# A change to a kernel

A Trainium2 kernel in Tile. Each change is traced through the code before it is run; then its result is given, and at the end why.

## The inputs

From the reference program:

~~~python
D_MODEL = 1024
BATCH = 1
SEQ = 512
DEPTH = 2
D_MIX = D_MODEL
LRU_WIDTH = D_MIX // 2
LRU_BLOCKS = 8
LRU_BLOCK = LRU_WIDTH // LRU_BLOCKS
LRU_CONV = 4
LRU_C = 8.0
RET_HEADS = 4
RET_WIDTH = D_MIX // 4
RET_HEAD_DIM = RET_WIDTH // RET_HEADS
RET_CHUNK = 128
ROPE_BASE = 10000.0
HG_HEADS = 4
HG_WIDTH = D_MIX // 4
HG_HEAD_DIM = HG_WIDTH // HG_HEADS
HG_CHUNK = 64
IN_SPLITS = [LRU_WIDTH, LRU_WIDTH] + [RET_WIDTH] * 4 + [HG_WIDTH] * 4
IN_COLS = sum(IN_SPLITS)
D_FF = ((8 * D_MODEL // 3 + 255) // 256) * 256
FFN_CONV = 3
NORM_EPS = 1e-6
kernel_name = "hymba_style_rglru_retention_hgrn2_convffn"
_drawn_inputs = setup_inputs
def setup_inputs(seed: int = 0) -> dict:
    key = jax.random.key(seed)
    ks = jax.random.split(key, 24)
    f32 = jnp.float32
    nrm = lambda k, shape, s: jax.random.normal(k, shape, f32) * s
    u = jax.random.uniform(ks[9], (DEPTH, LRU_WIDTH), f32, 0.9, 0.999)
    a0 = u ** (1.0 / LRU_C)
    lam = jnp.log(a0) - jnp.log1p(-a0)
    return {
        "x": nrm(ks[0], (BATCH, SEQ, D_MODEL), 1.0),
        "norm1_w": 1.0 + nrm(ks[1], (DEPTH, D_MODEL), 0.02),
        "w_in": nrm(ks[2], (DEPTH, D_MODEL, IN_COLS), D_MODEL ** -0.5),
        "lru_conv_w": nrm(ks[3], (DEPTH, LRU_CONV, LRU_WIDTH), LRU_CONV ** -0.5),
        "lru_conv_b": nrm(ks[4], (DEPTH, LRU_WIDTH), 0.01),
        "lru_wa": nrm(ks[5], (DEPTH, LRU_BLOCKS, LRU_BLOCK, LRU_BLOCK), LRU_BLOCK ** -0.5),
        "lru_ba": nrm(ks[6], (DEPTH, LRU_WIDTH), 0.01),
        "lru_wx": nrm(ks[7], (DEPTH, LRU_BLOCKS, LRU_BLOCK, LRU_BLOCK), LRU_BLOCK ** -0.5),
        "lru_bx": nrm(ks[8], (DEPTH, LRU_WIDTH), 0.01),
        "lru_lambda": lam,
        "ret_norm_w": 1.0 + nrm(ks[10], (DEPTH, RET_WIDTH), 0.02),
        "hg_lower_bounds": nrm(ks[11], (DEPTH, HG_WIDTH), 0.5),
        "hg_norm_w": 1.0 + nrm(ks[12], (DEPTH, HG_WIDTH), 0.02),
        "w_out": nrm(ks[13], (DEPTH, D_MIX, D_MODEL), D_MIX ** -0.5),
        "norm2_w": 1.0 + nrm(ks[14], (DEPTH, D_MODEL), 0.02),
        "ffn_w_up": nrm(ks[15], (DEPTH, D_MODEL, 2 * D_FF), D_MODEL ** -0.5),
        "ffn_conv_w": nrm(ks[16], (DEPTH, FFN_CONV, 2 * D_FF), FFN_CONV ** -0.5),
        "ffn_conv_b": nrm(ks[17], (DEPTH, 2 * D_FF), 0.01),
        "ffn_w_down": nrm(ks[18], (DEPTH, D_FF, D_MODEL), D_FF ** -0.5),
        "final_norm_w": 1.0 + nrm(ks[19], (D_MODEL,), 0.02),
    }
def setup_inputs(seed=0):
    import zlib
    import numpy as np
    out = dict(_drawn_inputs(seed))
    spreads = {}
    factors = {'lru_ba': 64.0,
     'lru_bx': 64.0,
     'ret_norm_w': 6.514,
     'hg_lower_bounds': 2.922,
     'hg_norm_w': 6.799,
     'norm2_w': 2.776,
     'ffn_conv_b': 5.553,
     'final_norm_w': 8.037,
     'lru_conv_b': 4.355}
    for name, (base, spread) in spreads.items():
        noise = np.random.default_rng([zlib.crc32(name.encode()), seed]).standard_normal(out[name].shape)
        drawn = base * np.exp(spread * noise) if base else spread * noise
        out[name] = __import__('jax').numpy.asarray(drawn.astype(out[name].dtype))
    for name, factor in factors.items():
        out[name] = (out[name] * factor).astype(out[name].dtype)
    return out
~~~

## The kernel

This version passes the check below. Parts that the changes do not touch are left out, as marked.

~~~python
from contextlib import ExitStack
import concourse.bass as bass
import concourse.tile as tile
from concourse import mybir
from concourse._compat import with_exitstack
F32 = mybir.dt.float32
F32R = mybir.dt.float32r
U8 = mybir.dt.uint8
I32 = mybir.dt.int32
AF = mybir.ActivationFunctionType
ALU = mybir.AluOpType
PSUM = bass.MemoryType.PSUM
S = 512
D = 1024
DEPTH = 2
KD = D // 128
NC = S // 128
NU = 22
GROUPS = [6, 6, 6, 4]
LEVELS = [1, 2, 4, 8, 16, 32, 64]
EPS = 1e-6
NRAW = 3
NMM = 4
# ... lines 24 to 31 left out
for _n, _w in (
    ("n1", 8), ("n2", 8), ("lcw", 16), ("lcb", 4), ("lba", 4), ("lbx", 4), ("lam", 4),
    ("rnw", 2), ("hnw", 2), ("lb", 2), ("fcw", 132), ("fcb", 44),
):
    PCOLS[_n] = _o
    _o += _w
PL = _o
CCOLS = {}
# ... lines 40 to 46 stand in the diff
CW = _o
MW = CCOLS["mask"][1] + 128
CSMALL = CCOLS["cos"][0]
WCOL = {"lx": 0, "lg": 512, "hg": 2816, "rg": 1792}
# ... lines 51 to 62 stand in the diff
YORDER = [6, 7, 4, 5, 0, 1, 2, 3]
class Flow:
    def __init__(self):
        self.now = 0.0
        self.mark = 0.0
        self.last = None
        self.free = {}
        self.dma = 0.0
        self.chains = []
        self.count = 0
    def spawn(self, gen, delay=0.0):
        self.chains.append([self.now + delay, self.count, None, gen])
        self.count += 1
    def later(self, delay, fn):
# ... lines 77 to 80 left out
        self.spawn(gen(), delay)
    def op(self, eng, cost):
        t = max(self.mark if eng != self.last else self.now, self.free.get(eng, 0.0)) + cost
        if eng == self.last:
            t += 0.12
        self.free[eng] = t
        self.last = eng
        self.mark = max(self.mark, t + HOP)
    def pe(self, cost):
        self.now += cost
        self.mark = max(self.mark, self.now + HOP)
    def load(self, nbytes):
        self.dma = max(self.dma, self.now + 1.6) + nbytes / 358e3
        return self.dma + 0.3
    def step(self):
        while True:
            ready = [c for c in self.chains if c[0] <= self.now and (c[2] is None or c[2]())]
# ... lines 98 to 100 left out
            self.mark, self.last = self.now, None
# ... lines 102 to 106 left out
            if callable(w):
                c[2] = w
                c[0] = self.now
            else:
                c[2] = None
                c[0] = self.mark if w is None else self.now + w
    def advance(self):
        t = [c[0] for c in self.chains if c[0] > self.now]
        assert t, "nothing to wait for"
        self.now = min(t)
    def run(self, main):
        for w in main:
# ... lines 119 to 123 left out
            self.mark, self.last = self.now, None
# ... lines 125 to 128 left out
class Timed:
# ... lines 130 to 132 left out
    def __getattr__(self, op):
        fn = getattr(self.eng, op)
        def call(*args, **kw):
            n = 1
            for d in (args[0] if args else kw["out"]).shape[1:]:
                n *= d
            ptr = any(hasattr(kw.get(a), "shape") for a in ("scale", "bias", "scalar1", "scalar"))
            if self.name == "A":
                c = 0.1 + n * 0.83e-3 + (0.1 if ptr else 0.0)
                t = self.TABLE.get(str(kw["func"]).split(".")[-1])
                if t and t != self.table:
# ... lines 144 to 150 stand in the diff
            return fn(*args, **kw)
        return call
class Slots:
    def __init__(self, n):
        self.n = n
    def free(self):
        return self.n > 0
    def take(self):
        if not self.n:
            yield self.free
        while not self.n:
            yield self.free
        self.n -= 1
    def give(self):
        self.n += 1
@with_exitstack
def kernel_body(ctx, tc, x_in, win, wout, wup, wdn, lruw, params, consts, out):
# ... lines 168 to 174 stand in the diff
    rawp = ctx.enter_context(tc.tile_pool(name="raw", bufs=NRAW))
    wp = ctx.enter_context(tc.tile_pool(name="wp", bufs=4))
    mm_ps = ctx.enter_context(tc.tile_pool(name="mm", bufs=NMM, space=PSUM))
    sm_ps = ctx.enter_context(tc.tile_pool(name="sm", bufs=8 - NMM, space=PSUM))
    ctx.enter_context(tc.manual_schedule())
    fl = Flow()
    T = nc.tensor
    V, A, G = Timed(fl, "V", nc.vector), Timed(fl, "A", nc.scalar), Timed(fl, "G", nc.gpsimd)
    mm = Slots(NMM)
    sm = Slots(8 - NMM)
# ... lines 185 to 188 left out
    msk = const.tile([128, len(LEVELS) - 1, 32], U8, name="msk")
    lamc = const.tile([128, DEPTH, 4, 3], F32, name="lamc")
    lbc = const.tile([128, DEPTH, 2, 2], F32, name="lbc")
    const.tile([128, 32], F32, name="pad")
    rpool.tile([128, 32], F32, name="pad")
    hmean = const.tile([128, 128], F32R, name="hmean")
    ones = const.tile([128, 128], F32R, name="ones")
    eps = const.tile([128, 1], F32, name="eps")
    x = [xpool.tile([128, S], F32, name=f"x{k}") for k in range(KD)]
    def cc(name):
# ... lines 199 to 205 stand in the diff
        return prm[:, o:o + n]
    starts = [sum(GROUPS[:i]) for i in range(len(GROUPS))]
    UPS = [[t for u in range(starts[g], starts[g] + GROUPS[g]) for t in (u, u + NU)] for g in range(len(GROUPS))]
    FFN = [("u", 0), ("u", 1), ("d", 0), ("u", 2), ("d", 1), ("u", 3), ("d", 2), ("d", 3)]
    wlist = []
    for l in range(DEPTH):
        wlist += [win[l, i] for i in range(len(WIN))]
        wlist += [wout[l, m] for m in range(KD)]
        for kind, g in FFN:
            if kind == "u":
# ... lines 216 to 224 left out
    def fetch():
        i = pos["raw"]
        if i < NW:
            pos["raw"] += 1
            w = wlist[i].shape[1]
            etas[i] = fl.load(128 * 4 * w)
# ... lines 231 to 236 left out
    def split_w(i):
        if i not in raws:
            yield lambda: i in raws
        if etas[i] > fl.now:
            yield etas[i] - fl.now
        raw = raws.pop(i)
        w = wlist[i].shape[1]
# ... lines 244 to 249 left out
        A.activation(out=wh[:, 0:w], in_=raw[:, 0:w], func=AF.Copy)
        yield None
        V.tensor_tensor(out=wl[:, 0:w], in0=raw[:, 0:w], in1=wh[:, 0:w].bitcast(F32), op=ALU.subtract)
        fetch()
        ready[i] = (wh, wl)
    def next_w(ahead=2):
        i = pos["use"]
        pos["use"] += 1
        while pos["prep"] < NW and pos["prep"] <= i + ahead and (pos["prep"] < HELD or i >= HELD - 2):
            fl.spawn(prep())
            fl.step()
# ... lines 261 to 263 left out
    def mm3(ps, ah, al, bh, bl, start, stop, cost=0.648):
# ... lines 265 to 267 left out
        fl.pe(cost)
    def small(cost, **kw):
        T.matmul(**kw)
        fl.pe(cost)
    def psum(shape, name):
        yield from sm.take()
        return sm_ps.tile(shape, F32, name=name, tag="sm")
    def drop(slots):
        fl.later(fl.mark - fl.now, slots.give)
    def rsqrt_cols(pool, ps, shape, name, bufs=1, out=None):
        v = pool.tile(shape, F32, name=f"{name}_v", bufs=bufs)
        r = pool.tile(shape, F32, name=f"{name}_rc", bufs=bufs)
        t = pool.tile(shape, F32, name=f"{name}_nt", bufs=bufs)
        V.tensor_scalar(out=v, in0=ps, scalar1=EPS, scalar2=None, op0=ALU.add)
        V.tensor_scalar(out=r.bitcast(I32), in0=v.bitcast(I32), scalar1=1, scalar2=None,
                        op0=ALU.logical_shift_right)
        V.tensor_scalar(out=r.bitcast(I32), in0=r.bitcast(I32), scalar1=-1, scalar2=0x5F3759DF,
                        op0=ALU.mult, op1=ALU.add)
        for i in range(3):
            V.tensor_tensor(out=t, in0=r, in1=r, op=ALU.mult)
            V.scalar_tensor_tensor(out=t, in0=t, scalar=-0.5, in1=v, op0=ALU.mult, op1=ALU.mult)
            if i == 2 and out is not None:
                t, r = (a.unsqueeze(len(shape)).to_broadcast(shape + [out.shape[-1]]) for a in (t, r))
# ... lines 291 to 293 left out
    def rsqrt_wide(sq, r, tile_of, weights, name):
        h, lo = tile_of(F32R, 0), tile_of(F32R, 1)
        A.activation(out=h, in_=sq, func=AF.Copy)
        yield None
        V.tensor_tensor(out=lo, in0=sq, in1=h.bitcast(F32), op=ALU.subtract)
        yield None
        ps = yield from psum([128, S], name)
        small(0.216, out=ps, lhsT=weights, rhs=h, start=True, stop=False)
        small(0.216, out=ps, lhsT=weights, rhs=lo, start=False, stop=True)
        yield None
        A.activation(out=r, in_=ps, func=AF.Ln, bias=eps)
        yield None
        A.activation(out=r, in_=r, func=AF.Exp, scale=-0.5)
        yield None
        t = sq
        A.activation(out=t, in_=r, func=AF.Square)
        yield None
        V.scalar_tensor_tensor(out=t, in0=ps, scalar=EPS, in1=t, op0=ALU.add, op1=ALU.mult)
        drop(sm)
        V.scalar_tensor_tensor(out=r, in0=t, scalar=-3.0, in1=r, op0=ALU.add, op1=ALU.mult)
# ... lines 314 to 319 left out
        n.nw, n.h, n.lo, n.sq, n.rb = nw, {}, {}, 0, None
# ... lines 321 to 326 left out
        A.activation(out=h, in_=x[k], func=AF.Copy, scale=n.nw(k))
        yield None
        V.scalar_tensor_tensor(out=lo, in0=x[k], scalar=n.nw(k), in1=h.bitcast(F32),
                               op0=ALU.mult, op1=ALU.subtract)
# ... lines 331 to 333 left out
    def square_x(n, k):
# ... lines 335 to 338 left out
        else:
            sq = rpool.tile([128, S], F32, name="sq", bufs=3)
# ... lines 341 to 350 left out
            yield from rsqrt_wide(n.ssq, v, lambda t, i: rpool.tile([128, S], t, name="sq", bufs=3), ones, "rms_ps")
            n.rb = v
            return
        ps = yield from psum([128, NC], "rms_ps")
# ... lines 355 to 361 left out
        ps = yield from psum([128, S], "rms_rps")
# ... lines 363 to 366 left out
        A.activation(out=rb, in_=ps, func=AF.Copy)
# ... lines 368 to 407 left out
        V.tensor_tensor(out=mx, in0=p0, in1=p1, op=ALU.max)
        ex = tp.tile([128, 2, 2], F32, name="sm_e")
        V.tensor_tensor(out=ex[:, 0, :], in0=p0, in1=mx, op=ALU.subtract)
        V.tensor_tensor(out=ex[:, 1, :], in0=p1, in1=mx, op=ALU.subtract)
        A.activation(out=ex, in_=ex, func=AF.Exp)
        V.tensor_tensor(out=mx, in0=ex[:, 0, :], in1=ex[:, 1, :], op=ALU.add)
        V.reciprocal(out=mx, in_=mx)
        for l in range(DEPTH):
            V.tensor_tensor(out=ex[:, l, :], in0=ex[:, l, :], in1=mx, op=ALU.mult)
        V.tensor_tensor(out=ex[:, 1, :], in0=ex[:, 0, :], in1=ex[:, 1, :], op=ALU.add)
# ... lines 418 to 454 left out
    def mixers(l, n):
        ms = ExitStack()
        mp = ms.enter_context(tc.tile_pool(name=f"mix{l}", bufs=1, reuse_waits="tile"))
        ps_of, evt = {}, set()
        y = {}
        sqs = Slots(2)
        def has(key):
            return lambda: key in evt
        def evac(key):
            yield lambda: key in ps_of and n.rb is not None
            yield from ev.take()
            t = mp.tile([128, S], F32, name="ev", bufs=NEV)
            V.tensor_tensor(out=t, in0=ps_of.pop(key), in1=n.rb, op=ALU.mult)
            drop(mm)
            yield None
            return t
        def evac_v(key):
            yield lambda: key in ps_of and n.rb is not None
            v = mp.tile([128, NC, 256], F32, name="v", bufs=2)
            for b, ps in enumerate(ps_of.pop(key)):
                for i in range(2):
                    c = 2 * b + i
                    A.activation(out=v[:, c, :], in_=ps[:, i, :], func=AF.Copy, scale=n.rc[:, c:c + 1])
                drop(mm)
                yield None
            return v
        hns = Slots(1)
        def head_norm(src, on, key):
            yield from hns.take()
            sq = mp.tile([128, S], F32, name="lr_a", bufs=4)
            v = mp.tile([128, S], F32, name="lr_a", bufs=4)
            def tile_of(t, i):
                return mp.tile([128, S], t, name=("hn_h", "hn_l")[i])
            A.activation(out=sq, in_=src, func=AF.Square)
            yield None
            yield from rsqrt_wide(sq, v, tile_of, hmean, "hn_ps")
            V.scalar_tensor_tensor(out=src, in0=src, scalar=-0.5, in1=v, op0=ALU.mult, op1=ALU.mult)
            drop(hns)
            on[key] = src
            evt.add(("on", key))
        def head_norm_cols(src, on, key):
            yield from sqs.take()
            sq = mp.tile([128, S], F32, name="sq", bufs=2)
            A.activation(out=sq, in_=src, func=AF.Square)
            yield None
            ps = yield from psum([128, NC, 2], "hn_ps")
            for c in range(NC):
                small(0.21, out=ps[:, c, :], lhsT=sq[:, c * 128:(c + 1) * 128], rhs=hm2)
            drop(sqs)
            yield None
            hx = low.tile([128, NC, 2, 64], F32, name="hc_x")
            rsqrt_cols(mp, ps, [128, NC, 2], "hc", bufs=2, out=hx)
            drop(sm)
            yield None
            ps = yield from psum([128, S], "hn_rps")
            for c in range(NC):
                small(0.22, out=ps[:, c * 128:(c + 1) * 128],
                      lhsT=hx[:, c].rearrange("p h n -> p (h n)"), rhs=ident)
            yield None
            V.tensor_tensor(out=src, in0=src, in1=ps, op=ALU.mult)
            drop(sm)
            on[key] = src
            evt.add(("on", key))
        def split_y(src, k):
            i = YORDER.index(k)
            yield has(("xfree", i))
            h = xwpool.tile([128, S], F32R, name=f"xh{i}")
            lo = xwpool.tile([128, S], F32R, name=f"xl{i}")
            A.activation(out=h, in_=src, func=AF.Copy)
# ... lines 524 to 527 left out
        def gated(key, on, okey, nw, k):
            g = yield from evac(key)
            yield from sqs.take()
            sg = mp.tile([128, S], F32, name="sq", bufs=2)
            A.activation(out=sg, in_=g, func=AF.Sigmoid)
            yield None
            G.tensor_tensor(out=g, in0=g, in1=sg, op=ALU.mult)
            drop(sqs)
            yield None
            yield has(("on", okey))
            V.scalar_tensor_tensor(out=on[okey], in0=on[okey], scalar=nw, in1=g, op0=ALU.mult, op1=ALU.mult)
            drop(ev)
            yield None
            yield from split_y(on[okey], k)
        def key_rows(src, fill):
            ps = yield from psum([128, NC - 1, 128], "k_tps")
            for c in range(NC - 1):
                T.transpose(ps[:, c, :], src[:, c * 128:(c + 1) * 128], ident)
                fl.pe(0.11)
            yield None
            kr = mp.tile([128, NC - 1, 128], F32, name="k_rows", bufs=2)
            fill(kr, ps)
# ... lines 550 to 556 stand in the diff
            yield None
            sv = low.tile([128, NC - 1, 128], F32, name="r_sv")
            V.scalar_tensor_tensor(out=sv, in0=ps, scalar=64.0,
                                   in1=hmean.bitcast(F32).unsqueeze(1).to_broadcast([128, NC - 1, 128]),
                                   op0=ALU.mult, op1=ALU.mult)
            for c in range(1, NC - 1):
                V.scalar_tensor_tensor(out=sv[:, c, :], in0=sv[:, c - 1, :], scalar=dec(c), in1=sv[:, c, :],
                                       op0=ALU.mult, op1=ALU.add)
# ... lines 565 to 598 stand in the diff
                    d0 = (2 * ft + h) * 64
                    small(0.13, out=ops[64 * h:64 * h + 64, cs], lhsT=v[:, c, d0:d0 + 64], rhs=sc(c, h),
                          start=False, stop=False, skip_group_check=True)
# ... lines 602 to 721 stand in the diff
                V.scalar_tensor_tensor(out=xc[:, d:], in0=xr[:, :S - d], scalar=pc(l, "lcw", (3 - d) * 4 + j),
                                       in1=xc[:, d:], op0=ALU.mult, op1=ALU.add)
            drop(ev)
            yield None
            xcs[j] = xc
            evt.add(("xc", j))
        def lru_batch():
            js = range(4)
            gts, av = {}, {}
            for j in js:
                yield has(("xc", j))
                pss = []
                for w in range(2):
                    pss.append((yield from psum([128, S], "lr_ps")))
                for w in range(2):
                    small(0.857, out=pss[w], lhsT=lw[:, w, j, :], rhs=xcs[j])
                yield None
                gts[j] = []
                for w, bn in ((0, "lba"), (1, "lbx")):
                    g = mp.tile([128, S], F32, name=f"lr_g{w}", bufs=4)
                    A.activation(out=g, in_=pss[w], func=AF.Sigmoid, bias=pc(l, bn, j))
                    drop(sm)
                    gts[j].append(g)
                G.tensor_tensor(out=gts[j][1], in0=gts[j][1], in1=xcs[j], op=ALU.mult)
            yield None
            yield has(("on", ("h", 0)))
            yield has(("on", ("h", 1)))
            for j in js:
                r = gts[j][0]
                a = mp.tile([128, S], F32, name="lr_a", bufs=4)
                A.activation(out=a, in_=r, func=AF.Exp, scale=lamc[:, l, j, 0:1])
                A.activation(out=xcs[j], in_=r, func=AF.Exp, scale=lamc[:, l, j, 1:2])
# ... lines 754 to 756 left out
            for j in js:
                V.scalar_tensor_tensor(out=xcs[j], in0=xcs[j], scalar=1.0, in1=gts[j][0], op0=ALU.add, op1=ALU.mult)
            yield None
            for j in js:
                A.activation(out=xcs[j], in_=xcs[j], func=AF.Sqrt)
                evt.add(("sqrt", j))
            yield None
            def scan(j):
                V.tensor_tensor(out=xcs[j], in0=xcs[j], in1=gts[j][1], op=ALU.mult)
                yield None
                V.tensor_tensor_scan(out=gts[j][1], data0=av[j], data1=xcs[j], initial=0.0, op0=ALU.mult, op1=ALU.add)
                hst[j] = gts[j][1]
                evt.add(("h", j))
            for j in js:
                fl.spawn(scan(j))
        def lru_gate(j):
            yield has(("sqrt", 3))
            g = yield from evac(("lg", j))
            A.activation(out=g, in_=g, func=AF.Gelu_apprx_tanh)
            yield None
            yield has(("h", j))
            V.tensor_tensor(out=hst[j], in0=hst[j], in1=g, op=ALU.mult)
# ... lines 779 to 793 stand in the diff
            G.tensor_tensor(out=sw, in0=sw, in1=cc("sin"), op=ALU.mult)
            yield None
            V.tensor_tensor(out=r, in0=r, in1=sw, op=ALU.add)
            yield None
            rot[kind, ft] = r
            evt.add((kind, ft))
        def ret_values():
            vv["r"] = yield from evac_v("rv")
            evt.add("rv")
        def ret_chain(ft):
            if ft:
                yield has(("rt_done", ft - 1))
            yield has(("rq", ft))
# ... lines 807 to 813 stand in the diff
            for c in range(NC):
                cs = slice(c * 128, (c + 1) * 128)
                for h in range(2):
                    hs = slice(64 * h, 64 * h + 64)
                    small(0.15, out=pss[h][:, c, :], lhsT=rk[hs, cs], rhs=rq[hs, cs])
            yield None
            for h in range(2):
                hd = 2 * ft + h
                V.scalar_tensor_tensor(out=st[:, h], in0=pss[h], scalar=kin[:, hd:hd + 1],
                                       in1=tri.unsqueeze(1).to_broadcast([128, NC, 128]), op0=ALU.mult, op1=ALU.mult)
                drop(sm)
            def fill(kr, ps):
                for h in range(2):
                    hs = slice(64 * h, 64 * h + 64)
                    A.activation(out=kr[:, :, hs], in_=ps[:, :, hs], func=AF.Copy,
# ... lines 829 to 835 stand in the diff
                            in1=gtab[ft].unsqueeze(1).to_broadcast([128, NC, 128]), op=ALU.mult)
            drop(sm)
            evt.add(("rt_done", ft))
            yield None
# ... lines 840 to 846 stand in the diff
            fl.spawn(lru_gate(j))
        fl.spawn(lru_batch())
        def ropes():
            for ft in range(2):
                for kind in ("rq", "rk"):
                    yield from rope(kind, ft)
        fl.spawn(ropes())
        fl.spawn(ret_values())
        for ft in range(2):
            fl.spawn(ret_chain(ft))
        for ft in range(2):
            fl.spawn(gated(("hg", ft), hon, ("h", ft), pc(l, "hnw", ft), 6 + ft))
        for ft in range(2):
            fl.spawn(gated(("rg", ft), ron, ("r", ft), pc(l, "rnw", ft), 4 + ft))
        def put(key):
            def done(i, ps):
                ps_of[key[i]] = ps
            return done
        i = 0
        while i < len(WNAMES):
            if WIN[i][0] == "v":
                banks = []
                ws = []
                for b in range(2):
                    yield from mm.take()
                    banks.append(mm_ps.tile([128, 2, 256], F32, name="vps", tag="mm"))
                for hf in range(2):
                    wh, wl = yield from next_w()
                    for c in range(NC):
                        ts = slice(c * 128, (c + 1) * 128)
                        for k in range(4):
                            sl = slice(k * 256, (k + 1) * 256)
                            kk = 4 * hf + k
                            mm3(banks[c // 2][:, c % 2, :], n.h[kk][:, ts], n.lo[kk][:, ts], wh[:, sl], wl[:, sl],
                                hf == 0 and k == 0 and c % 2 == 0, hf == 1 and k == 3 and c % 2 == 1, cost=0.327)
# ... lines 882 to 884 left out
            else:
# ... lines 886 to 888 left out
                yield from matmul_tiles(n, j - i, put(WNAMES[i:j]), first=i == 0, joint=i == l == 0,
                                        freed=(lambda k: evt.add(("xfree", k))) if j == len(WIN) else None)
# ... lines 891 to 894 left out
        def add_x(m, ps):
            V.tensor_tensor(out=x[m], in0=x[m], in1=ps, op=ALU.add)
            drop(mm)
# ... lines 898 to 900 left out
        while m < KD:
            pair = 2 if m == 0 else 1
            got = []
            for p in range(pair):
                w = yield from next_w()
                yield from mm.take()
                got.append((w, mm_ps.tile([128, S], F32, name="ops", tag="mm")))
            cut = KD - 2 if pair == 2 else KD
            for js in (range(cut), range(cut, KD)):
                for p in range(pair):
                    (wh, wl), ps = got[p]
                    for j in js:
# ... lines 913 to 915 left out
                        sl = slice(k * 128, (k + 1) * 128)
# ... lines 917 to 922 left out
            for p in range(pair):
                fl.spawn(add_x(m + p, got[p][1]), 0.2)
            m += pair
        return n2, fs
    def ffn(l, n, nxt):
# ... lines 928 to 931 left out
        def post(t, ps):
# ... lines 933 to 935 left out
            yield from hsl.take()
            hs = fp.tile([128, S], F32, name="hs", bufs=3)
            V.scalar_tensor_tensor(out=hs, in0=ps, scalar=-0.5, in1=n.rb, op0=ALU.mult, op1=ALU.mult)
# ... lines 939 to 967 left out
        def up(gi):
            ts = UPS[gi]
# ... lines 970 to 982 left out
                ps = mm_ps.tile([128, S], F32, name="dps", tag="mm")
# ... lines 984 to 991 left out
        def down_and_norm(gi):
            cnt = GROUPS[gi]
            H = S // 2
# ... lines 995 to 1000 left out
            def add_half(m, ps, ts, sps, hf):
# ... lines 1002 to 1004 left out
                if m == 0:
                    sq = acc[hf] = rpool.tile([128, S], F32, name="ssq")[:, :H]
                else:
                    sq = fp.tile([128, H], F32, name="cg")
# ... lines 1009 to 1064 left out
            for hf in range(2):
                ts = slice(hf * H, hf * H + H)
# ... lines 1067 to 1073 left out
                    ps = mm_ps.tile([128, H], F32, name="dps", tag="mm")
# ... lines 1075 to 1083 left out
        for kind, g in FFN:
# ... lines 1085 to 1091 left out
    def main():
# ... lines 1093 to 1120 left out
        def begin():
# ... lines 1122 to 1146 left out
            for k in range(KD):
# ... lines 1148 to 1150 left out
                else:
                    last = square_x(n, k)
                    next(last)
                    next(last)
            fl.free.update(A=17.5, V=18.0)
            fl.now = 4.2
            fl.spawn(last, 13.8)
            yield 15.5
            mskf = rpool.tile([128, MW], F32, name="sq", bufs=3)
            nc.sync.dma_start(out=mskf, in_=consts[:, CW - MW:CW])
            fl.load(128 * MW * 4)
# ... lines 1162 to 1164 left out
            V.tensor_copy(out=hmean, in_=mskf[:, 0:128])
            V.tensor_copy(out=ones, in_=dmean.to_broadcast([128, 128]))
            V.tensor_copy(out=msk.rearrange("p i r -> p (i r)"), in_=mskf[:, 128:])
# ... lines 1168 to 1170 left out
        fl.spawn(begin())
# ... lines 1172 to 1179 left out
    fl.run(main())
def _layout(inputs):
    import numpy as np
    a = {k: np.asarray(v) for k, v in inputs.items()}
    def cols(v):
        return v.reshape(-1, 128).T
    def tiles(w):
        k, c = w.shape[0] // 128, w.shape[1] // 128
# ... lines 1188 to 1190 left out
    for l in range(DEPTH):
        w = a["w_in"][l]
        ts = []
        for e in WIN:
            if e[0] == "f":
                ts.append(tiles(w[:, e[1]:e[1] + 128])[0])
            else:
                h = w[512 * e[2]:512 * e[2] + 512, e[1]:e[1] + 256]
                ts.append(h.reshape(4, 128, 256).transpose(1, 0, 2).reshape(128, 1024))
        if l == 0:
            t = np.stack(ts[:2]).reshape(2, 128, 2, 2, 256).transpose(2, 1, 3, 0, 4)
            ts[:2] = t.reshape(2, 128, 1024)
        win.append(np.stack(ts))
    win = np.stack(win)
    wout = np.stack([tiles(a["w_out"][l]) for l in range(DEPTH)])
    wup = np.stack([tiles(a["ffn_w_up"][l]) for l in range(DEPTH)])
    wdn = []
    for l in range(DEPTH):
# ... lines 1209 to 1212 left out
        wdn.append(np.concatenate(parts, axis=1))
    wdn = np.stack(wdn)
    lruw = np.zeros((DEPTH, 128, 2, 4, 128), a["lru_wa"].dtype)
    for i, nm in enumerate(("lru_wa", "lru_wx")):
# ... lines 1217 to 1219 left out
    ps = []
# ... lines 1221 to 1227 left out
    ps.append(cols(a["final_norm_w"]))
    params = np.concatenate(ps, axis=1)
    return [x, win, wout, wup, wdn, lruw, params] + _constants()
def _constants():
    import numpy as np
    f = np.float32
    c = np.zeros((128, CW), f)
    def put(name, v):
        o, w = CCOLS[name]
# ... lines 1237 to 1242 stand in the diff
    put("kout", np.exp(lg[None, :] * (128 - i[:, None])) * 0.125)
    put("g128", np.exp(lg[2 * np.arange(2)[None, :] + i[:, None] // 64] * 128))
    hi = (i[:, None] // 64 == np.arange(2)[None, :])
    put("hind", hi)
    put("hmean", (i[:, None] // 64 == i[None, :] // 64) / 64.0)
    put("hm2", hi / 64.0)
    put("dmean", 1.0 / D)
    inv = f(10000.0) ** (-np.arange(0, 64, 2, dtype=f) / f(64))
    ang = (np.arange(S, dtype=f)[:, None] * inv[None, :]).astype(f).astype(np.float64)
    put("cos", np.cos(ang).T[i % 32])
    put("sin", np.sin(ang).T[i % 32] * np.where(i % 64 < 32, -1.0, 1.0)[:, None])
    for ft in range(2):
        put(f"G{ft}", np.exp(lg[2 * ft + i // 64][:, None] * i[None, :]))
    m = np.zeros((128, len(LEVELS) - 1, 32), f)
    r = np.arange(32)
    for j, s in enumerate(LEVELS[:-1]):
        b = (r // s) * 2 * s
        m[:, j, :] = (i[:, None] % 64 >= b[None, :]) & (i[:, None] % 64 < b[None, :] + s)
    put("mask", m.reshape(128, -1))
    return [c]
_NAMES = ["x", "win", "wout", "wup", "wdn", "lruw", "params", "consts"]
def kernel(**inputs):
    import numpy as np
# ... lines 1266 to 1269 left out
    for name, v in zip(_NAMES, _layout(inputs)):
        v = np.ascontiguousarray(v)
        arrays[f"in_{name}_dram"] = v
        args.append(nc.dram_tensor(f"in_{name}_dram", v.shape, mybir.dt.from_np(v.dtype), kind="ExternalInput").ap())
    args.append(nc.dram_tensor("out_0_dram", (128, 2, KD, S // 2), F32, kind="ExternalOutput").ap())
# ... lines 1275 to 1278 left out
    return np.ascontiguousarray(o.transpose(2, 0, 1, 3).reshape(D, S).T).reshape(1, S, D)
~~~

## The check

Each version is built for the chip and then run in the instruction-level simulator with its race detector on. The run must end, and the outputs must be finite and agree with the reference within bounds. A version can fail by a data race, a semaphore race, a deadlock, NaN or inf, wrong values, a read of memory that it has not written, or a refusal by the build. The simulator fills memory that was never written with NaN and refuses most reads of bytes that still belong to an earlier tile. Tile gives a tile its slot at its first write; tiles of one tag take their slots in the order in which the code first writes them, while other ready work may be reordered; a deadlock over slots is found when the kernel is built. The race detector takes semaphore waits and drains, with what follows from them, as order. Queue order serves between TensorE's matmuls and transposes, except in the row-tile case below; on another engine it does not order a compute instruction's write after an earlier compute instruction's read, whatever the distance. It also counts as data races, when nothing orders them, two engines on one PSUM bank and 32-partition quadrant, reads included; two matmuls from different row tiles of one tiling mode into one bank and quadrant; and two Pool instructions in which different Q7 cores both read or both write the same 16 partitions, the cores being counted from each operand's start partition. A wait on an engine's compute instruction covers its earlier compute instructions. Most reads of SBUF or PSUM bytes last written under another tensor's name are refused, padding included.

## Change 1, to the kernel above

~~~diff
--- before.py
+++ after.py
@@ -40,7 +40,7 @@
 _o = 0
 for _n, _w in (
     ("ident", 128), ("tri", 128), ("kin", 4), ("kout", 4), ("g128", 2), ("hind", 2), ("hm2", 2), ("dmean", 1),
-    ("G0", 128), ("G1", 128), ("cos", S), ("sin", S), ("hmean", 128), ("mask", 192),
+    ("G0", 128), ("G1", 128), ("id64", 64), ("cos", S), ("sin", S), ("hmean", 128), ("mask", 192),
 ):
     CCOLS[_n] = (_o, _w)
     _o += _w
@@ -51,12 +51,12 @@
 TAIL = "lx0 lx1 lx2 lx3 hg0 hg1 rg0 rg1 lg0 lg1 lg2 lg3".split()
 TAIL = [(t[:2], int(t[2])) for t in TAIL]
 WIN = (
-    [("f", 2304), ("f", 2048), ("v", 2560, 0), ("v", 2560, 1), ("f", 2432), ("f", 2176)]
+    [("f", 2304), ("f", 2048), ("f", 2432), ("f", 2176), ("v", 2560, 0), ("v", 2560, 1)]
     + [("f", 1024), ("f", 1280), ("v", 1536, 0), ("v", 1536, 1), ("f", 1152), ("f", 1408)]
     + [("f", WCOL[n] + 128 * j) for n, j in TAIL]
 )
 WNAMES = (
-    [("hf", 0), ("hq", 0), "hv", None, ("hf", 1), ("hq", 1)]
+    [("hf", 0), ("hq", 0), ("hf", 1), ("hq", 1), "hv", None]
     + [("rq", 0), ("rk", 0), "rv", None, ("rq", 1), ("rk", 1)]
     + TAIL
 )
@@ -144,7 +144,7 @@
                     self.table = t
                     c += 1.29
             elif self.name == "V":
-                c = 0.07 + n * (0.52e-3 if op in ("tensor_copy", "tensor_scalar") else 1.04e-3) + (0.06 if ptr else 0.0)
+                c = 0.07 + n * (1.65e-3 if op == "copy_predicated" else 0.52e-3 if op in ("tensor_copy", "tensor_scalar") else 1.04e-3) + (0.06 if ptr else 0.0)
             else:
                 c = 0.15 + n * (0.8e-3 if op == "memset" else 2.1e-3)
             self.flow.op(self.name, c)
@@ -168,7 +168,7 @@
     nc = tc.nc
     low = ctx.enter_context(tc.tile_pool(name="low", bufs=1, reuse_waits="tile"))
     const = ctx.enter_context(tc.tile_pool(name="const", bufs=1))
-    low.tile([128, 2944], F32, name="spare")
+    low.tile([128, 896], F32, name="spare")
     xpool = ctx.enter_context(tc.tile_pool(name="xp", bufs=1))
     xwpool = ctx.enter_context(tc.tile_pool(name="xwp", bufs=1))
     rpool = ctx.enter_context(tc.tile_pool(name="rp", bufs=1))
@@ -199,7 +199,7 @@
         o, w = CCOLS[name]
         return csm[:, o:o + w] if o < CSMALL else cbig[:, o - CSMALL:o - CSMALL + w]
     ident, tri, kin, kout, g128 = cc("ident"), cc("tri"), cc("kin"), cc("kout"), cc("g128")
-    hind, hm2, dmean = cc("hind"), cc("hm2"), cc("dmean")
+    hind, hm2, dmean, id64 = cc("hind"), cc("hm2"), cc("dmean"), cc("id64")
     gtab = [cc("G0"), cc("G1")]
     def pc(l, name, j=0, n=1):
         o = l * PL + PCOLS[name] + j
@@ -550,7 +550,7 @@
             drop(sm)
             yield None
             return kr
-        def states_both(kr, v, ft, dec):
+        def states(kr, v, ft, dec):
             ps = yield from psum([128, NC - 1, 128], "k_mps")
             for c in range(NC - 1):
                 small(0.22, out=ps[:, c, :], lhsT=kr[:, c, :], rhs=v[:, c, 128 * ft:128 * ft + 128])
@@ -565,34 +565,12 @@
             drop(sm)
             yield None
             return sv
-        def states(kr, v, ft, dec):
-            ps = yield from psum([128, NC - 1, 64], "k_mps")
-            for c in range(NC - 1):
-                for h in range(2):
-                    hs = slice(64 * h, 64 * h + 64)
-                    d0 = (2 * ft + h) * 64
-                    small(0.06, out=ps[hs, c, :], lhsT=kr[:, c, hs], rhs=v[:, c, d0:d0 + 64], skip_group_check=True)
-            yield None
-            sv = mp.tile([128, NC - 1, 64], F32, name="k_sv", bufs=2)
-            V.tensor_copy(out=sv[:, 0, :], in_=ps[:, 0, :])
-            for c in range(1, NC - 1):
-                V.scalar_tensor_tensor(out=sv[:, c, :], in0=sv[:, c - 1, :], scalar=dec(c), in1=ps[:, c, :],
-                                       op0=ALU.mult, op1=ALU.add)
-            drop(sm)
-            yield None
-            return sv
         def mix_values(ft, v, sc, sv, q):
             ops = yield from psum([128, S], "k_o")
-            both = sv.shape[2] == 128
             for c in range(1, NC):
                 cs = slice(c * 128, (c + 1) * 128)
-                if both:
-                    small(0.22, out=ops[:, cs], lhsT=sv[:, c - 1, :], rhs=q[:, cs],
-                          start=c == 1, stop=False, skip_group_check=True)
-                else:
-                    for h in range(2):
-                        small(0.13, out=ops[64 * h:64 * h + 64, cs], lhsT=sv[:, c - 1, :], rhs=q[:, h, cs],
-                              start=c == 1, stop=False, skip_group_check=True)
+                small(0.22, out=ops[:, cs], lhsT=sv[:, c - 1, :], rhs=q[:, cs],
+                      start=c == 1, stop=False, skip_group_check=True)
             for c in range(NC):
                 cs = slice(c * 128, (c + 1) * 128)
                 for h in range(2):
@@ -602,120 +580,177 @@
             yield None
             return ops
         hon, ron = {}, {}
-        hfk, vv = {}, {}
+        vv = {}
+        qa = mp.tile([128, 2, 2 * S], F32, name="qp")
+        fa = mp.tile([128, 2 * S], F32, name="f")
+        ka = mp.tile([128, 2 * S], F32, name="k")
+        sta = mp.tile([128, 4 * NC, 128], F32, name="st")
+        NB = 2 * NC
         def hg_forget(ft):
             fp = yield from evac(("hf", ft))
-            f = mp.tile([128, S], F32, name="f", bufs=2)
-            kt = mp.tile([128, S], F32, name="k", bufs=2)
+            f, kt = fa[:, ft * S:ft * S + S], ka[:, ft * S:ft * S + S]
             lb, olb = lbc[:, l, ft, 0:1], lbc[:, l, ft, 1:2]
             A.activation(out=f, in_=fp, func=AF.Sigmoid)
             A.activation(out=kt, in_=fp, func=AF.Sigmoid, scale=-1.0)
             drop(ev)
             yield None
             V.tensor_scalar(out=f, in0=f, scalar1=olb, scalar2=lb, op0=ALU.mult, op1=ALU.add)
-            yield None
             V.tensor_scalar(out=kt, in0=kt, scalar1=olb, scalar2=None, op0=ALU.mult)
             yield None
-            hfk[ft] = (f, kt)
             evt.add(("hfk", ft))
         def hg_values():
-            vv["h"] = yield from evac_v("hv")
+            vz = low.tile([128, NC, 2, 256], F32, name="vz")
+            for b in range(2):
+                G.memset(vz[64 - 64 * b:128 - 64 * b, :, b, :], 0.0)
+            vv["h"] = v = yield from evac_v("hv")
+            for b in range(2):
+                bs = slice(64 * b, 64 * b + 64)
+                A.activation(out=vz[bs, :, b, :], in_=v[bs], func=AF.Copy)
+            vv["z"] = vz
+            yield None
             evt.add("hv")
-        def hg_chain(ft):
-            qp = mp.tile([128, 2, S], F32, name="qp", bufs=2)
-            G.memset(qp, 0.0)
+        def hg_query(ft):
+            ts = slice(ft * S, ft * S + S)
+            if ft == 0:
+                for h in range(2):
+                    G.memset(qa[64 - 64 * h:128 - 64 * h, h, :], 0.0)
+                G.memset(sta[64:128, :, 64:128], 0.0)
             q = yield from evac(("hq", ft))
             yield from sqs.take()
             sg = mp.tile([128, S], F32, name="sq", bufs=2)
             A.activation(out=sg, in_=q, func=AF.Sigmoid)
             yield None
             V.tensor_tensor(out=q, in0=q, in1=sg, op=ALU.mult)
-            drop(sqs)
             yield has(("hfk", ft))
-            f, kt = hfk[ft]
-            yield None
-            yield from sqs.take()
-            qk = mp.tile([128, S], F32, name="sq", bufs=2)
-            G.tensor_tensor(out=qk, in0=q, in1=kt, op=ALU.mult)
+            yield None
+            qk = sg
+            V.tensor_tensor(out=qk, in0=q, in1=ka[:, ts], op=ALU.mult)
+            V.tensor_tensor(out=q, in0=q, in1=fa[:, ts], op=ALU.mult)
+            yield None
             for h in range(2):
                 hs = slice(64 * h, 64 * h + 64)
-                V.tensor_tensor(out=qp[hs, h, :], in0=q[hs, :], in1=f[hs, :], op=ALU.mult)
+                A.activation(out=qa[hs, h, ts], in_=q[hs, :], func=AF.Copy)
             drop(ev)
-            yield None
-            st = mp.tile([128, NC * 2, 128], F32, name="st", bufs=2)
-            def diag():
-                dps = yield from psum([128, NC, 2], "hg_dps")
-                for c in range(NC):
-                    small(0.21, out=dps[:, c, :], lhsT=qk[:, c * 128:(c + 1) * 128], rhs=hind)
-                drop(sqs)
+            dps = yield from psum([128, NC, 2], "hg_dps")
+            for c in range(NC):
+                small(0.21, out=dps[:, c, :], lhsT=qk[:, c * 128:(c + 1) * 128], rhs=hind)
+            drop(sqs)
+            yield None
+            V.tensor_tensor(out=sta[:, ft * NB:ft * NB + NB, 0:64],
+                            in0=dps.rearrange("p c h -> p (c h)").unsqueeze(2).to_broadcast([128, NB, 64]),
+                            in1=id64.unsqueeze(1).to_broadcast([128, NB, 64]), op=ALU.mult)
+            drop(sm)
+            yield None
+            evt.add(("hq", ft))
+        def hg_chain():
+            for ft in range(2):
+                yield has(("hq", ft))
+            p = fa
+            for i, s in enumerate(LEVELS):
+                if s == 64:
+                    pl = yield from psum([128, NC, 2, 64], "hg_pl")
+                else:
+                    pl = yield from psum([128, NB, 2, 32], "hg_pl")
+                for c in range(NB):
+                    for b in range(1 if s == 64 else 2):
+                        m = 64 * (c % 2) if s == 64 else 64 * b
+                        q0 = c * 128 + 64 * b
+                        n = 128 if s == 64 else 64
+                        rhs = qa[:, :, q0:q0 + n].rearrange("p h (b t s) -> p h b t s", t=2, s=s)[:, :, :, 1, :]
+                        small(0.1 if s == 64 else 0.05,
+                              out=pl[m:m + 64, c // 2 if s == 64 else c].rearrange("p h (b s) -> p h b s", s=s),
+                              lhsT=ka[:, q0:q0 + 64], rhs=rhs, skip_group_check=True)
                 yield None
-                V.tensor_tensor(out=st,
-                                in0=dps.rearrange("p c h -> p (c h)").unsqueeze(2).to_broadcast([128, NC * 2, 128]),
-                                in1=ident.unsqueeze(1).to_broadcast([128, NC * 2, 128]), op=ALU.mult)
-                drop(sm)
-                evt.add(("diag", ft))
-            yield from diag()
-            p = f
-            for i, s in enumerate(LEVELS):
-                pl = yield from psum([128, NC, 2, 64 if s == 64 else 32], "hg_pl")
-                for c in range(NC):
-                    for b in range(1 if s == 64 else 2):
-                        m = 64 * b
-                        q0 = c * 128 + m
-                        n = 128 if s == 64 else 64
-                        rhs = qp[:, :, q0:q0 + n].rearrange("p h (b t s) -> p h b t s", t=2, s=s)[:, :, :, 1, :]
-                        small(0.22 if s == 64 else 0.083, out=pl[m:m + 64, c].rearrange("p h (b s) -> p h b s", s=s),
-                              lhsT=kt[:, q0:q0 + 64], rhs=rhs, skip_group_check=True)
-                yield None
-                nb2 = S // (2 * s)
+                nb2 = S // s
                 pv = p[:, 0:2 * nb2].rearrange("p (b t) -> p b t", t=2)
-                kl = kt.rearrange("p (b t s) -> p b t s", t=2, s=s)[:, :, 0, :]
-                G.tensor_tensor(out=kl, in0=kl, in1=pv[:, :, 1:2].to_broadcast([128, nb2, s]), op=ALU.mult)
-                go = fl.mark
-                fl.mark, fl.last = fl.now, None
-                qr = qp.rearrange("p h (b t s) -> p h b t s", t=2, s=s)[:, :, :, 1, :]
+                kl = ka.rearrange("p (b t s) -> p b t s", t=2, s=s)[:, :, 0, :]
+                V.tensor_tensor(out=kl, in0=kl, in1=pv[:, :, 1:2].to_broadcast([128, nb2, s]), op=ALU.mult)
+                qr = qa.rearrange("p h (b t s) -> p h b t s", t=2, s=s)[:, :, :, 1, :]
                 V.tensor_tensor(out=qr, in0=qr,
                                 in1=pv[:, :, 0].unsqueeze(1).unsqueeze(3).to_broadcast([128, 2, nb2, s]), op=ALU.mult)
-                go = max(go, fl.mark)
-                p2 = mp.tile([128, S // 2], F32, name=f"hg_p{ft}", bufs=2)
+                go = fl.mark
+                p2 = mp.tile([128, S], F32, name="hg_p", bufs=2)
                 V.tensor_tensor(out=p2[:, 0:nb2], in0=pv[:, :, 0], in1=pv[:, :, 1], op=ALU.mult)
                 if s == 64:
-                    A.activation(out=st[0:64, :, 64:128], in_=pl[0:64].rearrange("p c h t -> p (c h) t"), func=AF.Copy)
+                    for m in range(2):
+                        A.activation(out=sta[0:64].rearrange("p (c m h) q -> p c m h q", m=2, h=2)[:, :, m, :, 64:128],
+                                     in_=pl[64 * m:64 * m + 64], func=AF.Copy)
+                elif s == 32:
+                    for m in (0, 64):
+                        A.activation(out=sta[m:m + 32, :, 32:64], in_=pl[m:m + 32].rearrange("p c h q -> p (c h) q"),
+                                     func=AF.Copy)
                 else:
-                    for m in (0, 64):
-                        V.copy_predicated(
-                            out=st[m:m + 64, :, m:m + 64].rearrange("p g (b t s) -> p g b t s", t=2, s=s)[:, :, :, 1, :],
-                            mask=msk[m:m + 64, i, :].rearrange("p (b s) -> p b s", s=s).unsqueeze(1).to_broadcast(
-                                [64, NC * 2, 32 // s, s]),
-                            data=pl[m:m + 64].rearrange("p c h (b s) -> p (c h) b s", s=s),
-                        )
+                    V.copy_predicated(
+                        out=sta[:, :, 0:64].rearrange("p g (b t s) -> p g b t s", t=2, s=s)[:, :, :, 1, :],
+                        mask=msk[:, i, :].rearrange("p (b s) -> p b s", s=s).unsqueeze(1).to_broadcast(
+                            [128, 2 * NB, 32 // s, s]),
+                        data=pl.rearrange("p c h (b s) -> p (c h) b s", s=s),
+                    )
                 drop(sm)
                 p = p2
                 if s == 1:
-                    evt.add(("f_free", ft))
+                    evt.add("f_free")
                 yield go - fl.now
             def fill(kr, ps):
                 A.activation(out=kr, in_=ps, func=AF.Copy)
-            kr = yield from key_rows(kt, fill)
+            krs = []
+            for ft in range(2):
+                krs.append((yield from key_rows(ka[:, ft * S:ft * S + S], fill)))
             yield has("hv")
-            sv = yield from states(kr, vv["h"], ft, lambda c: p[:, c:c + 1])
-            ops = yield from mix_values(ft, vv["h"], lambda c, h: st[:, 2 * c + h, :], sv, qp)
-            o = mp.tile([128, S], F32, name="hg_on", bufs=2)
-            A.activation(out=o, in_=ops, func=AF.Copy)
+            v, vz = vv["h"], vv["z"]
+            ps = yield from psum([128, 2, NC - 1, 64], "k_mps")
+            for ft in range(2):
+                for c in range(NC - 1):
+                    for h in range(2):
+                        hs = slice(64 * h, 64 * h + 64)
+                        d0 = (2 * ft + h) * 64
+                        small(0.06, out=ps[hs, ft, c, :], lhsT=krs[ft][:, c, hs], rhs=v[:, c, d0:d0 + 64],
+                              skip_group_check=True)
+            yield None
+            sv = mp.tile([128, 2, NC - 1, 64], F32, name="k_sv")
+            V.tensor_copy(out=sv[:, :, 0, :], in_=ps[:, :, 0, :])
+            for ft in range(2):
+                for c in range(1, NC - 1):
+                    V.scalar_tensor_tensor(out=sv[:, ft, c, :], in0=sv[:, ft, c - 1, :],
+                                           scalar=p[:, ft * NC + c:ft * NC + c + 1], in1=ps[:, ft, c, :],
+                                           op0=ALU.mult, op1=ALU.add)
             drop(sm)
-            evt.add(("hg_done", ft))
-            yield None
-            yield from head_norm(o, hon, ("h", ft))
+            yield None
+            pss = []
+            for ft in range(2):
+                pss.append((yield from psum([128, S], "k_o")))
+            for ft in range(2):
+                ops = pss[ft]
+                for b in range(2):
+                    for c in range(NC):
+                        for h in range(2):
+                            d0 = (2 * ft + h) * 64
+                            small(0.1, out=ops[64 * h:64 * h + 64, c * 128 + 64 * b:(c + 1) * 128],
+                                  lhsT=vz[:, c, b, d0:d0 + 64], rhs=sta[:, ft * NB + 2 * c + h, 0:128 - 64 * b],
+                                  start=b == c == 0, stop=False, skip_group_check=True)
+                for c in range(1, NC):
+                    for h in range(2):
+                        small(0.11, out=ops[64 * h:64 * h + 64, c * 128:(c + 1) * 128], lhsT=sv[:, ft, c - 1, :],
+                              rhs=qa[:, h, ft * S + c * 128:ft * S + (c + 1) * 128],
+                              start=False, stop=False, skip_group_check=True)
+            yield None
+            for ft in range(2):
+                o = mp.tile([128, S], F32, name="hg_on", bufs=2)
+                A.activation(out=o, in_=pss[ft], func=AF.Copy)
+                drop(sm)
+                evt.add(("hg_done", ft))
+                fl.spawn(head_norm(o, hon, ("h", ft)))
+            yield None
         lw = mp.tile([128, 2, 4, 128], F32, name="lw")
         nc.sync.dma_start(out=lw, in_=lruw[l])
-        xc2, xcs, hst = {}, {}, {}
+        xc4, xcs, hst = [], {}, {}
         def lru_conv(j):
             yield has(("hg_done", 0))
             yield has(("hg_done", 1))
             xr = yield from evac(("lx", j))
-            if j // 2 not in xc2:
-                xc2[j // 2] = mp.tile([128, 2, S], F32, name="qp", bufs=2)
-            xc = xc2[j // 2][:, j % 2, :]
+            if not xc4:
+                xc4.append(mp.tile([128, 4, S], F32, name="qp"))
+            xc = xc4[0][:, j, :]
             A.activation(out=xc, in_=xr, func=AF.Identity, scale=pc(l, "lcw", 3 * 4 + j), bias=pc(l, "lcb", j))
             yield None
             for d in (1, 2, 3):
@@ -779,15 +814,17 @@
             drop(ev)
             yield None
             yield from split_y(hst[j], j)
-        rot = {}
+        rot, rots, rst = {}, {}, []
         def rope(kind, ft):
             a = yield from evac((kind, ft))
-            yield has(("hg_done", 1) if ft else ("f_free", 1))
+            yield has(("hg_done", 1) if ft else "f_free")
             sw = mp.tile([128, S], F32, name="sw")
             for b in range(4):
                 src = (b ^ 1) * 32
                 nc.scalar.dma_start(out=sw[b * 32:(b + 1) * 32, :], in_=a[src:src + 32, :])
-            r = mp.tile([128, S], F32, name="k" if ft else "f", bufs=2)
+            if ft not in rots:
+                rots[ft] = mp.tile([128, 2, S], F32, name="fk"[ft])
+            r = rots[ft][:, kind == "rk", :]
             V.tensor_tensor(out=r, in0=a, in1=cc("cos"), op=ALU.mult)
             drop(ev)
             yield 5.0
@@ -807,7 +844,9 @@
             yield has(("rk", ft))
             rq, rk = rot["rq", ft], rot["rk", ft]
             yield has(("hg_done", ft))
-            st = mp.tile([128, 2, NC, 128], F32, name="st", bufs=2)
+            if not rst:
+                rst.append(mp.tile([128, 2, 2, NC, 128], F32, name="st"))
+            st = rst[0][:, ft]
             pss = []
             for h in range(2):
                 pss.append((yield from psum([128, NC, 128], "rt_ps")))
@@ -829,7 +868,7 @@
                                  scale=kout[:, 2 * ft + h:2 * ft + h + 1])
             kr = yield from key_rows(rk, fill)
             yield has("rv")
-            sv = yield from states_both(kr, vv["r"], ft, lambda c: g128[:, ft:ft + 1])
+            sv = yield from states(kr, vv["r"], ft, lambda c: g128[:, ft:ft + 1])
             ops = yield from mix_values(ft, vv["r"], lambda c, h: st[:, h, c, :], sv, rq)
             o = mp.tile([128, S], F32, name="rt_on", bufs=2)
             V.tensor_tensor(out=o.rearrange("p (c n) -> p c n", c=NC), in0=ops.rearrange("p (c n) -> p c n", c=NC),
@@ -840,7 +879,8 @@
             yield from head_norm_cols(o, ron, ("r", ft))
         for ft in range(2):
             fl.spawn(hg_forget(ft))
-            fl.spawn(hg_chain(ft))
+            fl.spawn(hg_query(ft))
+        fl.spawn(hg_chain())
         fl.spawn(hg_values())
         for j in range(4):
             fl.spawn(lru_conv(j))
@@ -1237,6 +1277,7 @@
         c[:, o:o + w] = v
     i = np.arange(128)
     put("ident", np.eye(128))
+    put("id64", i[:, None] % 64 == np.arange(64)[None, :])
     put("tri", (i[:, None] <= i[None, :]))
     lg = np.log1p(-np.exp2(-5.0 - np.arange(4)))
     put("kin", np.exp(-lg[None, :] * i[:, None]) * 0.125)
~~~

### Trace

**1. Hunks.**
- CCOLS: `id64` (64 columns) before `cos`; `_constants` fills it with `i % 64 == q`.
- WIN/WNAMES: `hv` moves behind `("hq", 1)`.
- `Timed`: cost of `copy_predicated`.
- `spare`: 2944 → 896 columns.
- `states_both` becomes `states`; the old `states` and the `both` branch go.
- New tiles: `qa` (tag qp), `fa` (f), `ka` (k), `sta` (st), `vz` (pool `low`), `hg_p`, `k_sv`.
- `hg_query(ft)` and one `hg_chain()`; PSUM `hg_dps`, `hg_pl`, `k_mps`, `k_o`, all tag sm, 4 slots.
- `xc4` (qp), `rots` (f, k) and `rst` (st) reuse those tags with one slot each.

**2. Weight order.** WIN 2304, 2048, 2432, 2176 pairs with hf0, hq0, hf1, hq1, the same column for each name as before. The first two tiles are unchanged, so the `l == 0` interleave of `ts[:2]` fits. The first group grows from 2 to 4 tiles, equal to NMM. Lines 886 to 888 and `matmul_tiles` are left out.

**3. Space, bytes per partition.**
- `spare` frees 2048×4 = 8192; `vz` takes 4×2×256×4 = 8192. Pool `low` is unchanged.
- qp: 2×4096 before, 8192 now. f and k: 4096 each in both versions. st: 2×4096 before, 8192 now.
- `hg_p`: 2 tags×2×1024 before, 2×2048 now. `k_sv`: 1536 in both.
- `id64` adds 256.
- PSUM: `hg_pl` 8×2×32×4 = 2048, at s=64 4×2×64×4 = 2048, `k_mps` 1536. Each fits one bank.

**4. Who writes `qa`?** h=0: memset on partitions 64:128, activation on 0:64. h=1: the reverse. The memsets span all 1024 columns; each ft fills its 512. `hg_chain` waits for both `("hq", ft)` events, so `qa` is covered.

**5. Who writes `sta`?**
- Columns 0:64: the `dps`×`id64` product, all partitions, blocks 0:8 and 8:16. Partition p gets its diagonal at column p%64.
- `[64:128, :, 64:128]`: memset.
- `[0:64, :, 64:128]`: the s=64 copy. Block g = 4·pair + 2m + h, source `pl[64m:64m+64, pair]`. Chunk c=5 has `m = 64`, index 2, so g = 8+2+h = 2c+h. The indices agree.

The copy reads partitions 64:128 of PSUM and writes 0:64 of SBUF, both aligned at 64 with equal counts.

Does s=32 equal the masked form? Mask level 5: `b = (r//32)*64 = 0`, rows with `i%64 < 32`. The activation copies rows m:m+32 into columns 32:64, the t=1 half. It is the same selection. For s<32 the output block shape [128,16,32//s,s] matches mask and data.

**6. Level loop.** `nb2 = S//s` counts 1024/(2s) blocks. At s=1 it is 512 and `pv` covers `fa[:, 0:1024]`. At s=2 `pv` reads `p[0:512]`, just written. At s=64 it is 8, so the final `p[:, ft*4+c]` is chunk c of ft. The largest index read is 6. `hg_p` alternates two slots; trip i+1 writes the slot last read in trip i−1... corrected: trip 2 writes slot 0 while reading slot 1, and slot 0's tile was last read in trip 1. No cycle arises.

Do the `hg_pl` matmuls collide? `lhsT=ka[:, q0:q0+64]` has K=128, one row tile. Columns are disjoint, nothing accumulates, so cleared bits lose no data. At s=64 both partition halves are written for all 4 indices.

**7. Mixing matmuls.** For b=0, rhs = `sta[:, g, 0:128]`; `vz[:, c, 0]` is zero on partitions 64:128 and selects keys 0:64 against queries 0:128. For b=1, `vz` is zero on 0:64, rhs columns 0:64, output columns c·128+64 to (c+1)·128: keys 64:128 against queries 64:128. The unselected `sta` rows are finite by step 5, so zero times them is zero.

Do the written-bits hold? The Trainium skill, "PSUM — Partial Sum Buffer", says a start clears the bits of the bank only on the quadrants written. `start=b == c == 0` fires for h=0 (partitions 0:64) and h=1 (64:128) separately. c=1..3 at b=0 overwrite on clear bits, then b=1 and the state terms add. All are K=128. The state term uses `qa[:, h]`, whose zero half removes the other head's `sv` rows.

**8. `vz`.** The memsets zero `[64:128, :, 0]` and `[0:64, :, 1]`; the activations fill the complements. `vz` has one slot in `low`; layer 1's memset follows layer 0's readers, which depend on nothing in layer 1.

**9. Pool neighbours.** Up to five memsets on partition halves can sit together in the Pool queue: two on `qa`, one on `sta`, two on `vz`. The check counts cores from each operand's start partition. All five operands start at 0 or 64 with 64 partitions, so two memsets on one half use the same counted core per 16 partitions, and different halves share no partition. Is a 128-partition Pool write adjacent to one starting at 64? There partition 64 is core 4 against counted core 0. The old 128-partition `G.memset(qp)`, `G` qk and `G` kl are removed. The next Pool work is the `gts` and `sw` products. `sw` is a different tensor. It depends on `f_free` through `rope`, after level 1's matmuls and Vector ops, which wait on the `qa` memsets. Layer 0's start-up lies partly in left-out lines. Later 128-partition writes to tags qp and st come from Scalar and Vector.

**10. Tag reuse with one slot.**
- `rots[0]` (f): `fa` is last read at s=1; `f_free` is added after those reads are traced.
- `rots[1]` (k) and `xc4` (qp): created after `hg_done` 1; `ka` and `qa` are read no more.
- `rst` (st): created after `hg_done` 0. Both ft's mixing matmuls are traced before either `hg_done`, so `sta` is finished.
- `rots[ft][:, kind == "rk", :]` indexes with a Python bool, an int subclass, giving 0 or 1. The indexing code is not printed; this is a possible refusal, nothing more.
- `k_rows` has two slots, both held until `k_mps`; `ret_chain` writes its own only after `hg_done`.

**11. Slot counters.** `evac` slots: ropes hold one waiting on `f_free` or `hg_done`, and `lru_conv` takes none until `hg_done`. `hg_chain` needs only sm slots once both queries end, and both queries precede the rope tiles in WIN. `hg_query` holds one `sqs` through `dps`; two queries use both, then release. `hg_chain` takes two sm at once; `lru_batch` and `ret_chain` take theirs only after `hg_done`. `hv` banks need two mm slots, freed when hf and hq are evacuated. NEV is left out. `o` is bound per call to `head_norm`, serialised by `hns`.

**12. Access patterns.** At s=1, `qr` is [128,2,512,1] and `kl` [128,512,1]; at most three free dims remain after h and b in each case. In-place `qk = sg` follows the read of `sg` on the Vector engine, ordered by Tile's tracked dependency.

**13. Weighing.** No printed line gives a certain fault. Possible ones, in order: a refusal over the bool index or the partition-shifted copy; a Pool-core race around the half-partition memsets; a slot deadlock in left-out code. The riskiest new access is the b=0 read of `sta[:, g, 0:128]`, closed by `G.memset(sta[64:128, :, 64:128], 0.0)` with the s=64 copy. The version is expected to pass.

Verdict before the run: it passes the check (chance of passing: 62 in 100).

### Result

The version passed the check. It also gave the right result on a Trainium2 chip.

## Why change 1 passed

A near version failed with a data race:

~~~text
PsumBankConflict: PSUM bank conflict (core 0): PE WRITE(k_o_1076) and the earlier PE WRITE(k_o_1076) both use PSUM bank 6, partitions 0-31, and nothing orders them: the earlier instruction is PE instruction #559 and engine PE is only synchronized with PE instructions through #522. PSUM collision: two Tensor Engine matmuls from different row tiles (stationary operands at SBUF partitions 0 and 64, tiling mode 64x64) write the same PSUM bank quadrant (partitions 0-63 and 0-63) without ordering. The PE array runs different row tiles of one tiling mode concurrently; on trn2 this is NRT error 1004 (PSUM_COLLISION) at 4 or more fp32 columns per matmul and silently wrong sums at 1-2 columns.
[cut]
~~~

From that version to this one (the hunks that bear on the fault; one other is left out):

~~~diff
--- before.py
+++ after.py
@@ -600,5 +600,13 @@
             evt.add(("hfk", ft))
         def hg_values():
-            vv["h"] = yield from evac_v("hv")
+            vz = low.tile([128, NC, 2, 256], F32, name="vz")
+            for b in range(2):
+                G.memset(vz[64 - 64 * b:128 - 64 * b, :, b, :], 0.0)
+            vv["h"] = v = yield from evac_v("hv")
+            for b in range(2):
+                bs = slice(64 * b, 64 * b + 64)
+                A.activation(out=vz[bs, :, b, :], in_=v[bs], func=AF.Copy)
+            vv["z"] = vz
+            yield None
             evt.add("hv")
         def hg_query(ft):
@@ -607,4 +615,5 @@
                 for h in range(2):
                     G.memset(qa[64 - 64 * h:128 - 64 * h, h, :], 0.0)
+                G.memset(sta[64:128, :, 64:128], 0.0)
             q = yield from evac(("hq", ft))
             yield from sqs.take()
@@ -689,5 +698,5 @@
                 krs.append((yield from key_rows(ka[:, ft * S:ft * S + S], fill)))
             yield has("hv")
-            v = vv["h"]
+            v, vz = vv["h"], vv["z"]
             ps = yield from psum([128, 2, NC - 1, 64], "k_mps")
             for ft in range(2):
@@ -714,16 +723,14 @@
                 ops = pss[ft]
                 for b in range(2):
-                    bs = slice(64 * b, 64 * b + 64)
                     for c in range(NC):
                         for h in range(2):
                             d0 = (2 * ft + h) * 64
                             small(0.1, out=ops[64 * h:64 * h + 64, c * 128 + 64 * b:(c + 1) * 128],
-                                  lhsT=v[bs, c, d0:d0 + 64], rhs=sta[bs, ft * NB + 2 * c + h, 0:128 - 64 * b],
+                                  lhsT=vz[:, c, b, d0:d0 + 64], rhs=sta[:, ft * NB + 2 * c + h, 0:128 - 64 * b],
                                   start=b == c == 0, stop=False, skip_group_check=True)
                 for c in range(1, NC):
                     for h in range(2):
-                        hs = slice(64 * h, 64 * h + 64)
-                        small(0.11, out=ops[hs, c * 128:(c + 1) * 128], lhsT=sv[hs, ft, c - 1, :],
-                              rhs=qa[hs, h, ft * S + c * 128:ft * S + (c + 1) * 128],
+                        small(0.11, out=ops[64 * h:64 * h + 64, c * 128:(c + 1) * 128], lhsT=sv[:, ft, c - 1, :],
+                              rhs=qa[:, h, ft * S + c * 128:ft * S + (c + 1) * 128],
                               start=False, stop=False, skip_group_check=True)
             yield None
~~~

The weakest place is the mixing loop into `k_o`. For one `h`, the `b=0` and `b=1` matmuls both write `ops[64 * h:64 * h + 64, ...]` in one bank. The near version used `lhsT=v[bs, c, d0:d0 + 64]` and `rhs=sta[bs, ...]`, 64 rows each, starting at partition 0 for `b=0` and 64 for `b=1`. Its state term used `lhsT=sv[hs, ft, c - 1, :]`, so with `h=0` it wrote partitions 0-63 from row 0 after `b=1` had written them from row 64. Its message names such a pair: stationary operands "at SBUF partitions 0 and 64, tiling mode 64x64", both writing partitions 0-63. In that loop this is likely a `b=1`, `h=0` matmul against an earlier `b=0`, `h=0` one; the ids do not say which.

The rule stands in the message and in the Trainium skill, "PSUM — Partial Sum Buffer": matmuls from different row tiles of one tiling mode must not write one bank and quadrant unordered. The two agree. That queue order does not serve across row tiles is stated in the check.

This version uses `lhsT=vz[:, c, b, d0:d0 + 64]` and `rhs=sta[:, ...]`, and for the state term `lhsT=sv[:, ft, c - 1, :]` and `rhs=qa[:, h, ...]`, all 128 partitions, so every write comes from one row tile. The earlier kernel was protected likewise by `lhsT=v[:, c, d0:d0 + 64]`.

The wider contraction is right because the `vz` memsets zero the other key half, and `G.memset(sta[64:128, :, 64:128], 0.0)` fills the block that `b=0` now reads and nothing else writes. In the state term the zero half of `qa[:, h]` removes the other head's `sv` rows. Without the `sta` memset the read would meet bytes that nothing had written under the name of `sta` (not run).

The trace in hindsight. Step 7 decided it with "All are K=128" and the zero halves of `vz`; step 5 supplied the `sta` memset. The row-tile rule was applied aloud only to `hg_pl` in step 6, and step 13 ranked the `sta` read above it.

Step 3's "f and k: 4096 each in both versions" holds when recounted: 2×2048 = 4096 before and 1024×4 = 4096 now. Step 6 withdraws its own first clause on `hg_p`. Step 9 is false where it says "The next Pool work is the `gts` and `sw` products": `gated` also issues `G.tensor_tensor(out=g, in0=g, in1=sg, op=ALU.mult)` on 128 partitions. Step 9 also takes `f_free` for an order on the chip, but `evt` is a set read while the kernel is built, so the semaphore waits there were not traced.

Steps 2, 9 and 11 rested on left-out lines (`matmul_tiles`, the start-up, NEV); step 10 left the bool index open. The pass settles these, the partition-shifted copy and the memset neighbours for this build; the chip run confirms the values.

To carry over. When matmuls are split by halves of the contraction and write the same PSUM bank and quadrant, check the start partition and row count of each `lhsT`: operands at 0 and 64 in one tiling mode are different row tiles. If they are widened to 128 rows with zero padding, check that every newly read block of both operands has a writer.
